# A change to a kernel

A Trainium2 kernel in raw Bass. Each change is traced through the code before it is run; then its result is given, and at the end why.

## The inputs

From the reference program:

~~~python
D_MODEL = 1024
BATCH = 1
SEQ = 512
DEPTH = 1
RMS_EPS = 1e-6
NEG_INF = -1e30
S5_WIDTH = D_MODEL // 2
S5_GROUP = 16
S5_GROUPS = S5_WIDTH // S5_GROUP
S5_STATE = 64
N_Q_HEADS = 16
N_KV_HEADS = 4
HEAD_DIM = 64
Q_PER_KV = N_Q_HEADS // N_KV_HEADS
WINDOW = 128
ATTN_BLOCK = 128
N_BUCKETS = 32
MAX_DISTANCE = 128
PEER_HEADS = 8
PEER_KEY_DIM = 128
N_SUB_KEYS = 128
N_EXPERTS = N_SUB_KEYS * N_SUB_KEYS
PEER_TOPK = 16
PEER_TOKEN_BLOCK = 128
Q_WIDTH = N_Q_HEADS * HEAD_DIM
KV_WIDTH = N_KV_HEADS * HEAD_DIM
GATE_WIDTH = 2 * D_MODEL
IN_WIDTH = S5_WIDTH + Q_WIDTH + 2 * KV_WIDTH + GATE_WIDTH
D_MIX = D_MODEL
NSA_HEADS = 8
NSA_KV_HEADS = 2
NSA_WIDTH = NSA_HEADS * HEAD_DIM
KV_W = NSA_KV_HEADS * HEAD_DIM
CONV_GROUPS = 8
CONV_WIDTH = D_MIX - NSA_WIDTH
CONV_K = 3
CMP_BLK = 32
CMP_STRIDE = 16
SEL_BLK = 64
SEL_TOPN = 8
WINDOW_2 = 512
Q_BLK = 64
FORCE_SCORE = 1e4
REL_BUCKETS = 32
REL_MAX_DIST = 128
PEER_NKEYS = 128
PEER_EXPERTS = PEER_NKEYS * PEER_NKEYS
EPS = 1e-6
def setup_inputs(seed=0):
    out = dict(first_inputs(seed))
    for name, value in second_inputs(seed + 1).items():
        if name != "x":
            out[name + "_2"] = value
    return out
def setup_inputs(seed=0):
    import zlib
    import numpy as np
    out = dict(_drawn_inputs(seed))
    spreads = {}
    factors = {'ln1_g': 7.381,
     'b_gate': 8.0,
     's5_lambda_re': 64.0,
     's5_lambda_im': 3.021,
     's5_log_step': 3.048,
     's5_b_re': 4.052,
     's5_b_im': 4.129,
     's5_c_re': 4.071,
     's5_c_im': 4.059,
     'q_norm_g': 8.0,
     'k_norm_g': 8.0,
     'rel_bias_table': 5.583,
     'attn_sinks': 8.0,
     'ln2_g': 8.0,
     'peer_w_query': 3.349,
     'peer_sub_keys': 3.357,
     'peer_u': 3.693,
     'peer_v': 3.346,
     'ln_mix_g_2': 2.737,
     'ln_ffn_g_2': 22.581,
     'cmp_pe_k_2': 29.893,
     'cmp_pe_v_2': 25.86,
     'norm_attn_g_2': 38.182,
     'norm_conv_g_2': 39.208,
     'b_mod_2': 3.212,
     'rel_table_2': 3.02}
    for name, (base, spread) in spreads.items():
        noise = np.random.default_rng([zlib.crc32(name.encode()), seed]).standard_normal(out[name].shape)
        drawn = base * np.exp(spread * noise) if base else spread * noise
        out[name] = __import__('jax').numpy.asarray(drawn.astype(out[name].dtype))
    for name, factor in factors.items():
        out[name] = (out[name] * factor).astype(out[name].dtype)
    return out
~~~

## The kernel

This version passes the check below. Parts that the changes do not touch are left out, as marked.

~~~python
import math
from contextlib import ExitStack
import numpy as np
import concourse.bass as bass
from concourse import mybir
from concourse.alu_op_type import AluOpType as ALU
ACT = mybir.ActivationFunctionType
F32 = mybir.dt.float32
U32 = mybir.dt.uint32
AXX = mybir.AxisListType.X
NT = 4
# ... lines 12 to 25 stand in the diff
    def __getattr__(self, name):
        return lambda *a, **k: self
class Book:
# ... lines 29 to 31 left out
    def put(self, mark, sem, value):
        assert mark not in self.now, mark
# ... lines 34 to 54 left out
    def wait_own(self):
        self.until(*self.last)
    def wait_ge(self, *mark):
        if self.book.known:
            self.until(*self.book.known[mark])
# ... lines 60 to 68 left out
def build(nc, A, out, act_counts):
    ctx = ExitStack()
    with ctx:
# ... lines 72 to 78 left out
        def carve(base, start, *shape, dt=F32):
            n = int(np.prod(shape))
            ap = base[:, start:start + n]
            if dt != F32:
                ap = ap.bitcast(dt)
            if len(shape) == 2:
                ap = ap.rearrange("p (a b) -> p a b", b=shape[1])
            if len(shape) == 3:
                ap = ap.rearrange("p (a b c) -> p a b c", b=shape[1], c=shape[2])
            return ap, start + n
        def bc(ap, shape):
            return ap.broadcast_to(shape)
        ps_all = ctx.enter_context(nc.psum_tensor("ps", [128, 8, 512], F32))
        PS = [ps_all[:, i, :] for i in range(8)]
# ... lines 93 to 95 left out
        def P3(bank, n=4):
# ... lines 97 to 104 left out
        idx = sb("idx", [128, 2, 128], U32)
        gate = sb("gate", [128, 2, 128])
# ... lines 107 to 115 left out
        gt2 = sb("gt2", [128, D])
        finr = sb("finr", [128, D])
# ... lines 118 to 123 left out
        rowA = sb("rowA", [128, D])
        rowB = sb("rowB", [128, D])
        big = sb("big", [128, 5120])
        pers = sb("pers", [128, 13312])
# ... lines 128 to 134 stand in the diff
        qgc, kgc, dcol = cols[:, 8:9], cols[:, 9:10], cols[:, 10:14]
        lnm, ngc, ccol = cols[:, 16:24], cols[:, 24:32], cols[:, 32:40]
# ... lines 137 to 139 left out
        Ec, o = carve(pers, o, 16, 128)
        Es, o = carve(pers, o, 16, 128)
        bias1, o = carve(pers, o, 16, 256)
        kT1, o = carve(pers, o, 2, 512)
        v1, o = carve(pers, o, 2, 256)
        BT, o = carve(pers, o, 8, 128)
        CT, o = carve(pers, o, 32, 32)
# ... lines 147 to 156 left out
        sq, o = carve(big, o, 1024)
        b0, o = carve(big, o1 + 512, 4, 128)
        b1, o = carve(big, o, 4, 128)
        b2, o = carve(big, o, 4, 128)
# ... lines 161 to 166 left out
        mx1, nm1, sm1 = cols2[:, 20:36], cols2[:, 36:52], cols2[:, 52:68]
        sc1 = gt2[:, :].rearrange("p (a b) -> p a b", a=4)
# ... lines 169 to 190 stand in the diff
        q2, o = carve(big, o, 512)
        zz, o2 = carve(big, o, 512)
        kwv, o = carve(big, o2, 288)
        cw, o = carve(big, o, 3, 512)
        c1, o = carve(big, o, 512)
        blk_, o = carve(big, o2, 2, 32, 16)
        hraw, o = carve(big, o, 2, 64)
        hk, o = carve(big, o, 2, 8)
        pc, o = carve(big, o, 8, 32)
        vbd, o = carve(big, o, 2, 256)
        ptc, o = carve(big, o, 2, 128)
        sc2, o = carve(big, o2, 2, 512)
        PT2, o = carve(big, o, 2, 512)
        tmp2, o = carve(big, o, 512)
# ... lines 205 to 211 left out
        rsc2 = finr[:, :]
        bmod = [finr[:, 256:1024].rearrange("p (b c) -> p b c", c=128),
# ... lines 214 to 221 stand in the diff
            r = {"halves": halves}
            r["s2"], p = carve(base, o, 256)
            r["cand"], p = carve(base, p, 16, 16)
            r["oh"], o = carve(base, o, 2, 16, 16)
            for nm, shape, dt in (("vals", (2, 16), F32), ("ixu", (2, 16), U32), ("ixf", (2, 16), F32),
# ... lines 227 to 232 stand in the diff
            r = {}
            r["oh"], o = carve(base, o0, w)
            r["mk"], o = carve(base, o, w)
# ... lines 236 to 242 stand in the diff
        ctm, o = carve(rflat, o, 32, 32)
        ea, o = carve(rflat, o, 16, 64)
        assert o <= 3328
        mrow = [finr[:, 0:128], finr[:, 128:256]]
        first = [carve(rflat, 512 * k, 4, 128)[0] for k in range(3)]
# ... lines 248 to 269 left out
            return first if n == 0 else (b0, b1, b2)
        def mods_of(n, g):
# ... lines 272 to 279 stand in the diff
            def dot(s):
                n, k = divmod(s, 128)
# ... lines 282 to 290 left out
            def wmul(n):
                V.stage("wmul")
                V.wait_ge("gelu", n)
                V.wait_ge("gate", n, 7)
# ... lines 295 to 326 left out
            def slots(x):
                back = V.here
                while V.slot < x and V.slot < END:
                    c = V.slot
                    V.slot += 1
                    n, k = divmod(c, 128)
                    if c < NSLOT:
# ... lines 334 to 340 stand in the diff
                    if k == LAG - 128 + 5 and n >= 6:
                        finish2(n - 2)
                V.stage(back)
            def pace(n, part, f=0.0):
                slots(place(n, part, f))
            def tt(out, a_, b_, op):
                return v.tensor_tensor(out, a_, b_, op)
# ... lines 348 to 360 left out
            def setup1():
# ... lines 362 to 369 left out
                C2 = float(np.float32(2 * math.pi - C1))
                C3 = 2 * math.pi - C1 - C2
                for which, turn_ in (("sn", 0.0), ("cs", 0.25)):
# ... lines 373 to 379 left out
                    chained(lambda: v.scalar_tensor_tensor(w2, w1, -C3, w2, ALU.mult, ALU.add))
# ... lines 381 to 388 stand in the diff
                V(tt(w0, magc, cs, ALU.mult))
# ... lines 390 to 416 left out
                while n < 128:
                    ac = bc(Ec[:, :, n - 1:n], [128, 16, n])
                    as_ = bc(Es[:, :, n - 1:n], [128, 16, n])
# ... lines 420 to 426 left out
                V(v.memset(hst, 0.0))
# ... lines 428 to 443 stand in the diff
                rstd(n, "n", 0, D)
                V(ts(xr[:, :], hres[:, i, :], st[:, 0:1], None, ALU.mult, None), ("xr", n))
                pace(n, "norm", 0.5)
                V.stage("norm")
                if n:
                    V.wait_ge("scores", n - 1)
                for hh in range(2):
                    V.wait_ge("xr_t", n, hh)
                    V.wait_ge("cols")
                    V(tt(xT[:, 4 * hh:4 * hh + 4, :], P3(hh), bc(g1c[:, 4 * hh:4 * hh + 4].unsqueeze(2), [128, 4, 128]),
                         ALU.mult), ("xT", n, hh))
            def gate_logits(n, b):
                g_ = gt[:, 512 * (b - 4):512 * (b - 3)]
                V.stage("win")
                V.wait_ge("win", n, b)
# ... lines 459 to 520 left out
            def att_scores(n, g, step):
# ... lines 522 to 524 left out
                V.wait_ge("a_sc", n, g)
# ... lines 526 to 585 left out
            def att_pt(n, g):
                s0 = 128 if n == 0 else 0
                V.stage("att")
                V.wait_ge("a_tr", n, g)
# ... lines 590 to 632 left out
            def branch1(n):
# ... lines 634 to 666 left out
                for b in range(2):
# ... lines 668 to 670 left out
                    V.wait_ge("wout", n, b)
# ... lines 672 to 684 left out
            def route(n):
                i, blk, b = n % 4, n // 4, n % 2
# ... lines 687 to 718 left out
            def gates(n, h):
                R = RB[n // 4]
                V.stage("top")
                V.wait_ge("g_exp", n, h)
                V(v.reciprocal(R["zs"][:, h:h + 1], R["zs"][:, h:h + 1]))
                chained(lambda: ts(gate[:, n % 2, 16 * h:16 * h + 16], R["best"][:, h, :], R["zs"][:, h:h + 1], None,
                                   ALU.mult, None), ("gate", n, h))
            def top(n, h, pause=None):
                R, b = RB[n // 4], n % 2
                vals, ixu, ixf, cand, best, pos = [R[k] for k in ("vals", "ixu", "ixf", "cand", "best", "pos")]
                pij, pf, oh, ee, nb = [R[k] for k in ("pij", "pf", "oh", "ee", "nb")]
                V.stage("top")
                if h == 0:
                    V.wait_ge("sS", n, 3)
                for k in range(2):
                    top16(R["halves"][h // 4][:, 2 * (h % 4) + k, :], R["s2"][:, 0:128], vals[:, k, :], ixu[:, k, :])
                chained(lambda: v.tensor_copy(ixf, ixu))
                V(tt(cand, bc(vals[:, 0, :].unsqueeze(2), [128, 16, 16]), bc(vals[:, 1, :].unsqueeze(1), [128, 16, 16]),
                     ALU.add))
                if pause:
                    pace(*pause)
                    V.stage("top")
                V.wait_own()
                top16(cand.rearrange("p a b -> p (a b)"), R["s2"], best[:, h, :], pos)
                V(ts(nb[:, h:h + 1], best[:, h, 0:1], -1.0, None, ALU.mult, None), ("g_nb", n, h))
                V.wait_own()
                V(ts(pij[:, 0, :], pos, 4, None, ALU.logical_shift_right, None))
                V(ts(pij[:, 1, :], pos, 15, None, ALU.bitwise_and, None))
                chained(lambda: v.tensor_copy(pf, pij))
                V.wait_ge("iot")
                chained(lambda: tt(oh, bc(pf.unsqueeze(3), [128, 2, 16, 16]), iob, ALU.is_equal))
                chained(lambda: tt(oh, oh, bc(ixf.unsqueeze(2), [128, 2, 16, 16]), ALU.mult))
                chained(lambda: v.tensor_reduce(ee, oh, AXX, ALU.add))
                if n and h == 0:
                    V.wait_ge("idxT_t", n - 1)
                chained(lambda: v.scalar_tensor_tensor(idx[:, b, 16 * h:16 * h + 16], ee[:, 0, :], 128.0, ee[:, 1, :],
                                                       ALU.mult, ALU.add), ("idx", n, h))
                V(v.scalar_tensor_tensor(idxf[:, 16 * h:16 * h + 16], ee[:, 0, :], 128.0, ee[:, 1, :],
                                         ALU.mult, ALU.add), ("idxf", n, h))
                if h:
                    gates(n, h - 1)
            def norm2(n):
                i = n - 4
                V.stage("norm")
                rstd(n, "n", 0, D)
                V(ts(xr[:, :], hres[:, i, :], st[:, 0:1], None, ALU.mult, None), ("xr", n))
                pace(n, "norm", 0.5)
                V.stage("norm")
# ... lines 767 to 772 left out
                          *([("xT", n, hh)] if j == 3 else []))
# ... lines 774 to 784 stand in the diff
                    if b == 0:
                        V(v.tensor_copy(q2.rearrange("p (r g d) -> p g r d", g=2, d=64),
                                        PS[4].rearrange("p (g r d) -> p g r d", g=2, r=4)), ("we", n, 0))
                    if b == 3:
                        V(v.tensor_copy(zz, PS[5]), ("we", n, 3))
                    if b == 4:
                        chained(lambda: tt(zz, zz, PS[4], ALU.mult), ("we", n, 4))
            def conv2(n):
                i = n - 4
                pace(n, "conv", 0.0)
                V.stage("conv")
# ... lines 796 to 805 left out
                pace(n, "conv", 0.5)
                V.stage("conv")
                V.wait_ge("q2_t", n)
# ... lines 809 to 816 stand in the diff
                nc_ = 8 * i + 7
                n0 = 0 if i == 0 else 8 * i - 1
                nn = nc_ - n0
                pace(n, "cmp", 0.0)
                V.stage("cmp")
# ... lines 822 to 827 left out
                V.wait_own()
# ... lines 829 to 835 stand in the diff
                          *([("c_blk", n, isk)] if g else []))
                pace(n, "cmp", 0.4)
                V.stage("cmp")
                V.wait_ge("c_k", n)
                V(v.tensor_copy(kcc[:, n0:nc_], PS[3][:, 0:nn]), ("kcc", n))
# ... lines 841 to 846 left out
                                        PS[2 + g][32 * r_:32 * r_ + 32, 128:192]), *([("vbd", n)] if g * r_ == 3 else []))
# ... lines 848 to 863 stand in the diff
                V.stage("cmp")
                V.wait_ge("c_exp", n)
                V(v.tensor_reduce(sm2[:, 0:8], pcv, AXX, ALU.add), *([] if i == 0 else [("c_p", n)]))
                if i == 0:
                    V.wait_ge("rmask")
                    V(ts(pcv, pcv, rmask[:, 0:1], None, ALU.mult, None), ("c_p", n))
# ... lines 870 to 872 left out
                pace(n, "cmp", 0.8)
                V.stage("cmp")
# ... lines 875 to 878 left out
                V(tt(o3, PS[2].rearrange("p (h d) -> p h d", d=64), bc(sm2[:, 0:8].unsqueeze(2), [128, 8, 64]),
                     ALU.mult), ("c_end", n))
# ... lines 881 to 886 stand in the diff
                    hb_, c = h % 2, k
                    V.stage("att")
# ... lines 889 to 895 stand in the diff
                    if k % 2:
                        V.stage("att")
                        V.wait_ge("a_tr", n, k)
                        if k >= 2:
                            V.wait_ge("a_pv", n, k - 2)
                        V(v.tensor_copy(PT2[:, 1, 0:Wk], PS[3][:, 0:Wk]), ("a_pt", n, k))
                def ends(br):
                    V.stage("att")
                    V.wait_ge("a_ex", n, 8 * br + 7)
                    sl = sm2[:, 8 + 8 * br:16 + 8 * br]
                    V(v.reciprocal(sl, sl))
# ... lines 907 to 921 left out
            def wout2(n):
# ... lines 923 to 941 left out
                for b in range(2):
# ... lines 943 to 946 left out
                    V.wait_ge("wout", n, b)
# ... lines 948 to 950 left out
            for n in range(4):
# ... lines 952 to 969 left out
                for h in range(2):
                    pace(n, "top", h / 2)
                    top(n, h, (n, "top", h / 2 + 0.25))
                pace(n, "top", 1.0)
            for n in range(4, 8):
# ... lines 975 to 978 left out
                win2(n)
                conv2(n)
                cmp2(n)
# ... lines 982 to 992 stand in the diff
            Q = Loads(S)
            def act(out, in_, f, **kw):
                return a.activation(out, in_, f, **kw)
            def gelu(n):
                sl = aw[:, n % 2, :]
                S.stage("gelu")
                S.wait_ge("dot", 128 * n + 127)
                S(act(sl, sl, ACT.Gelu if n < 4 else ACT.Gelu_apprx_tanh), ("gelu", n))
# ... lines 1001 to 1054 left out
            def pace(n, part, f=0.0):
                slots(place(n, part, f))
# ... lines 1057 to 1072 left out
            def norm(n):
# ... lines 1074 to 1082 left out
            def gates(n, h):
                R = RB[n // 4]
                S.stage("top")
                S.wait_ge("g_nb", n, h)
                S(act(R["best"][:, h, :], R["best"][:, h, :], ACT.Exp, bias=R["nb"][:, h:h + 1],
                      accum_out=R["zs"][:, h:h + 1]), ("g_exp", n, h))
            def win1(n):
                for b in range(8):
# ... lines 1091 to 1095 left out
                    S.wait_ge("win", n, b)
# ... lines 1097 to 1121 left out
            def mid1(n):
                s0 = 128 if n == 0 else 0
                for g in range(4):
# ... lines 1125 to 1133 left out
                    S.wait_ge("a_tr", n, g)
# ... lines 1135 to 1160 left out
            def route(n):
                i = n % 4
                halves = RB[n // 4]["halves"]
# ... lines 1164 to 1181 left out
                for p in range(4):
                    hv_ = halves[p % 2].rearrange("p (h k) c -> p h k c", k=2)
                    S(act(hv_[:, :, p // 2, :], P3(p), ACT.Copy), ("sS", n, p))
                pace(n, "route", 1.0)
            def mod_out(b):
                S.stage("mod")
                S.wait_ge("mod_e", b)
                Q(a.dma_start(modd[b:b + 1, :].rearrange("o (j c) -> (o j) c", c=128), mrow[b % 2][0:128:32, :]),
                  "modo%d" % (b % 2), ("modo", b))
            def win2(n):
# ... lines 1192 to 1199 stand in the diff
                        S.wait_ge("win", n, b)
                    if b == 1:
                        S(act(bk, p, ACT.Copy), ("we", n, 1))
                    if b == 2:
                        S(act(kwv[:, 0:256], p[:, 0:256], ACT.Copy), ("kwv", n))
                        S(act(gg, p[:, 256:280], ACT.Sigmoid), ("we", n, 2), ("we_g", n))
                    if b == 5:
                        S(act(cm, p, ACT.Copy), ("we", n, 5))
            def cmp2(n):
                i = n - 4
                nc_ = 8 * i + 7
                n0 = 0 if i == 0 else 8 * i - 1
# ... lines 1212 to 1222 left out
                pace(n, "cmp", 0.3)
                S.stage("cmp")
                for isk in (1, 0):
                    S.wait_ge("c_ht", n, isk)
                    src = PS[3 - isk][0:64, 64:80].rearrange("p (g b) -> p g b", g=2)[:, :, 0:nn]
                    dst = hk[0:64, :, 0:nn] if isk else hv[0:64, :, n0:nc_]
                    S(act(dst, src, ACT.Gelu_apprx_tanh), ("c_h", n, isk))
                pace(n, "cmp", 0.7)
                S.stage("cmp")
                S.wait_ge("c_sub", n)
                S(act(pc[:, :, 0:nc_], pc[:, :, 0:nc_], ACT.Exp), ("c_exp", n))
# ... lines 1234 to 1242 stand in the diff
                              accum_out=sm2[:, 8 + k:9 + k]), ("a_ex", n, k))
                    if k >= 2 and k % 2 == 0:
                        S.wait_ge("a_tr", n, k - 2)
                        if k >= 4:
                            S.wait_ge("a_pv", n, k - 4)
                        S(act(PT2[:, 0, 0:Wk], PS[2][:, 0:Wk], ACT.Copy), ("a_pt", n, k - 2))
            def wout2(n):
                pace(n, "wout", 0.0)
                S.stage("wout")
# ... lines 1252 to 1257 left out
            for n in range(4):
# ... lines 1259 to 1268 left out
                route(n)
                for h in range(2):
                    pace(n, "top", h / 2 + 0.25)
                    gates(n, h)
                pace(n, "top", 1.0)
            for n in range(4, 8):
                norm(n)
                win2(n)
                cmp2(n)
# ... lines 1278 to 1287 stand in the diff
        def tensor_program(t):
            T = Lane("t", t, sems, book)
# ... lines 1290 to 1306 left out
            def banks_free(n):
                if n < 8:
                    T.wait_ge("xT", n, 1)
                    T.wait_ge("sS", n - 1, 3)
                else:
                    T.wait_ge("sS", 7, 3)
# ... lines 1313 to 1347 left out
            def slots(x):
                back = T.here
                while T.slot < x and T.slot < END:
                    c = T.slot
                    T.slot += 1
# ... lines 1353 to 1359 stand in the diff
                    if k == LAG - 128 + 2 and n >= 2:
                        permute(n - 2)
                T.stage(back)
            def pace(n, part, f=0.0):
                slots(place(n, part, f))
# ... lines 1365 to 1369 left out
            def project(n, name, lhsT, part, f0, f1, *first, after={}):
                mine = [u for u in units if u[0] == n and u[1] == name]
                for k, (_, _, b, u, nk, _, _, nn, _) in enumerate(mine):
# ... lines 1373 to 1387 left out
                    if 4 * u + 4 == nk and b in after:
# ... lines 1389 to 1405 stand in the diff
                T.wait_ge("xr", n)
                if n:
                    T.wait_ge("sS", n - 1, 3)
                for hh in range(2):
                    turn([xr[:, 128 * (4 * hh + j):128 * (4 * hh + j) + 128] for j in range(4)], hh, ("xr_t", n, hh))
                pace(n, "norm", 0.9)
            def turn_u(n):
                T.stage("qk")
                T.wait_ge("we", n, 0)
                if n == 0:
                    T.wait_ge("bias_lv", 1)
# ... lines 1417 to 1555 left out
            def route(n):
# ... lines 1557 to 1597 left out
            def cmp2(n):
                i = n - 4
                nc_ = 8 * i + 7
                n0 = 0 if i == 0 else 8 * i - 1
# ... lines 1602 to 1650 left out
            def att2(n):
                i = n - 4
                Wk = 128 * (i + 1)
                def sc_(k):
                    br, h = divmod(k, 8)
                    g, r_ = h // 4, h % 4
                    T.stage("att")
                    if k == 0:
                        T.wait_ge("ksT", n)
# ... lines 1660 to 1665 stand in the diff
                def tr_(k):
                    T.stage("att")
# ... lines 1668 to 1670 left out
                    turn([sc2[:, k % 2, 128 * j:128 * j + 128] for j in range(i + 1)], 2 + k % 2, ("a_tr", n, k))
                def pv_(k):
                    br, h = divmod(k, 8)
                    g = h // 4
                    T.stage("att")
# ... lines 1676 to 1692 left out
            def wout2(n):
                pace(n, "wout", 0.2)
                T.stage("wout")
# ... lines 1696 to 1699 left out
                project(n, "wout", xk, "wout", 0.5, 1.0, ("onT", n, 0), ("onT", n, 1), ("a_acc", n, 0), ("a_acc", n, 1))
            for n in range(4):
# ... lines 1702 to 1711 stand in the diff
                    project(0, "win", xk, "win", 0.0, 1.0, ("xT", 0, 0), ("xT", 0, 1),
# ... lines 1713 to 1717 left out
                route(n)
                pace(n, "top", 1.0)
            for n in range(4, 8):
                norm(n)
                project(n, "win", xk, "win", 0.0, 1.0, ("xT", n, 0), ("xT", n, 1), ("q_e", n - 1, 1))
# ... lines 1723 to 1726 left out
                route(n)
                pace(n, "top", 1.0)
            slots(END)
        def gpsimd_program(p):
            G = Lane("p", p, sems, book)
            Q = Loads(G)
            G.wait_ge("bias_lv", 0)
# ... lines 1734 to 1744 stand in the diff
            G.wait_ge("bias_d", 1)
            for f, (kind, s) in enumerate(fetches):
                n, k = divmod(s, 128)
                tab = A[("peer_u" if kind == "u" else "peer_v") + ("" if n < 4 else "_2")][0]
                if kind == "u":
                    G.wait_ge("idx", n, k // 16)
# ... lines 1751 to 1756 left out
                Q(p.indirect_dma_start(out=ring[:, f % RING, :], out_offset=None, in_=tab,
                                       in_offset=bass.IndirectOffsetOnAxis(ap=ix, axis=0)),
                  "ring%d" % (f % RING), ("fetch", f))
        def sync_program(s):
            Y = Lane("s", s, sems, book)
            Q = Loads(Y)
            def load(dst, src, *mark):
                Q(s.dma_start(dst, src), "_".join(str(m) for m in mark), mark)
            def unit(k):
                n, name, b, u, nk, key, c0, nn, at = units[k]
                if k >= NWS:
                    Y.wait_ge("unit_used", k - NWS)
# ... lines 1769 to 1775 stand in the diff
                load(B["mk"][0:nh, :], A["k_mask" + sfx], "bias_mk", blk)
            def extra(k):
                n, name, b, u = units[k][0:4]
                if n < 4 and (name, b, u) == ("win", 2, 0):
                    if n:
                        Y.wait_ge("h", n - 1, 1)
                    Q(s.dma_start(gt, A["b_gate"][0].unsqueeze(0).broadcast_to([128, 2048])), "gt", ("gt", n))
                if (n, name, b, u) == (2, "win", 4, 0):
                    for q in range(12):
                        Y.wait_ge("modo", q)
# ... lines 1786 to 1789 left out
                if (n, name, b, u) == (4, "win", 3, 0):
                    Y.wait_ge("X", 3)
                    load(rowA[:, :], A["ln_ffn_g_2"].broadcast_to([128, D]), "lnf")
                    Y.wait_ge("h", 3, 1)
                    load(w1k, A["k_w1k"], "w1k")
                    load(w1v, A["k_w1v"], "w1v")
                    load(w2k, A["k_w2k"], "w2k")
                    load(w2v, A["k_w2v"], "w2v")
                    load(pek, A["k_pek"], "pek")
# ... lines 1799 to 1813 stand in the diff
                    load(skT[:, :, :], A["k_sk2"], "skT", 1)
                    Y.wait_ge("gate", 3, 7)
                    load(rowB[:, :], modr[3:4, :].broadcast_to([128, 1024]), "modrow", 3)
                    load(gt2[:, :], modr[5:6, :].broadcast_to([128, 1024]), "modrow", 5)
                if (n, name, b, u) == (5, "win", 0, 0):
                    Y.wait_ge("rowA", 1)
                    load(finr[:, :], A["ln_final_g_2"].unsqueeze(0).broadcast_to([128, D]), "finr")
            load(hres[:, 0, :], A["x"][0, 0:128, :], "x", 0)
# ... lines 1822 to 1829 stand in the diff
            for k in range(2, NWS):
                unit(k)
            load(BT[:, :, :], A["k_s5b"], "BT")
            load(snk, A["attn_sinks"].broadcast_to([128, 16]), "snk")
            load(iot[:, :], A["k_iota"], "iot")
            load(rmask[:, :], A["k_rmask"], "rmask")
            for k in range(2):
                load(bmod[k], A["k_bmod"][:, k, :, :], "bmod", k)
            load(shm[:, :, :], A["k_shift"], "shm")
            load(skT[:, :, :], A["k_sk1"], "skT", 0)
            load(rowA[:, :], A["ln2_g"].broadcast_to([128, D]), "rowA", 0)
# ... lines 1841 to 1869 left out
def _bucket(dist):
    d = np.maximum(dist, 1).astype(np.float32)
    large = 16 + (np.log(d / 16) / math.log(8) * 16).astype(np.int32)
    return np.where(dist < 16, np.maximum(dist, 0), np.minimum(large, 31))
def _constants():
    c = {"k_ident": np.eye(128, dtype=np.float32)}
    sh = np.zeros((128, 4, 128), np.float32)
# ... lines 1877 to 1881 left out
                sh[128 + t - back, 2 + k, t] = 1
# ... lines 1883 to 1893 stand in the diff
def kernel(**inputs):
# ... lines 1895 to 1897 left out
    I = {k: np.asarray(v) for k, v in inputs.items()}
    arr = _constants()
    for k in ("x", "b_gate", "rel_bias_table", "attn_sinks", "ln2_g", "peer_u", "peer_v", "ln_ffn_g_2",
              "conv_w_2", "peer_u_2", "peer_v_2", "rel_table_2", "ln_final_g_2"):
# ... lines 1902 to 1937 left out
    for nm, k in (("k_sk1", "peer_sub_keys"), ("k_sk2", "peer_keys_2")):
        arr[nm] = I[k][0].transpose(1, 3, 0, 2).reshape(128, 8, 128)
    for nm, k in (("k_w1k", "cmp_wk1_2"), ("k_w1v", "cmp_wv1_2")):
        w = I[k][0].reshape(32, 64, 64).transpose(1, 0, 2)
        arr[nm] = np.concatenate([w, w], 0)
    for nm, k in (("k_w2k", "cmp_wk2_2"), ("k_w2v", "cmp_wv2_2")):
        arr[nm] = np.concatenate([I[k][0]] * 2, 0)
    for nm, k in (("k_pek", "cmp_pe_k_2"), ("k_pev", "cmp_pe_v_2")):
        arr[nm] = np.concatenate([I[k][0].T] * 2, 0)
    A, maps = {}, {}
    for k, a in arr.items():
        a = np.ascontiguousarray(a)
        maps["in_" + k] = a
        A[k] = nc.dram_tensor("in_" + k, a.shape, mybir.dt.from_np(a.dtype), kind="ExternalInput").ap()
# ... lines 1952 to 1955 left out
~~~

## The check

Each version is built for the chip and then run in the instruction-level simulator with its race detector on. The run must end, and the outputs must be finite and agree with the reference within bounds. A version can fail by a data race, a semaphore race, a deadlock, NaN or inf, wrong values, a read of memory that it has not written, or a refusal by the build. The simulator fills memory that was never written with NaN and refuses most reads of bytes that still belong to an earlier tile.

## Change 1, to the kernel above

~~~diff
--- before.py
+++ after.py
@@ -12,14 +12,13 @@
 NEG = -1e30
 D = 1024
 W1 = 384
-W2 = 640
 RING = 8
 NWS = 4
 NSLOT = 1024
 LAG = 136
 END = NSLOT + LAG + 8
 L1_PARTS = (("norm", 4), ("win", 24), ("qk", 6), ("mid", 46), ("branch", 22), ("route", 12), ("top", 14))
-L2_PARTS = (("norm", 5), ("win", 23), ("conv", 5), ("cmp", 10), ("att", 24), ("wout", 7), ("route", 8), ("top", 46))
+L2_PARTS = (("norm", 5), ("win", 27), ("conv", 5), ("cmp", 13), ("att", 40), ("wout", 10), ("route", 14), ("top", 14))
 class Blank:
     def then_inc(self, sem, by):
         return self
@@ -128,7 +127,7 @@
         rflat = ring[:, :, :].rearrange("p a b -> p (a b)")
         iob = bc(iot[:, :].unsqueeze(1).unsqueeze(1), [128, 2, 16, 16])
         L1d = nc.dram_tensor("L1d", [16, 16, W1], F32, kind="Internal").ap()
-        L2d = nc.dram_tensor("L2d", [8, 16, W2], F32, kind="Internal").ap()
+        L2d = nc.dram_tensor("L2d", [8, 16, W1], F32, kind="Internal").ap()
         modd = nc.dram_tensor("modd", [12, 512], F32, kind="Internal").ap()
         modr = modd.rearrange("(a b) c -> a (b c)", b=2)
         g1c = cols[:, 0:8]
@@ -169,22 +168,22 @@
         PT1 = rowB[:, :].rearrange("p (a b) -> p a b", a=4)
         pair = ps_all[:, 2:4, :].rearrange("p b (h z c) -> p z h b c", h=2, z=2)
         o = 0
-        bias2, o = carve(pers, o, 8, 512)
+        bias2, o = carve(pers, o, 8, 256)
         w1k, o = carve(pers, o, 32, 64)
         w1v, o = carve(pers, o, 32, 64)
         w2k, o = carve(pers, o, 64)
         w2v, o = carve(pers, o, 64)
         pek, o = carve(pers, o, 32)
         pev, o = carve(pers, o, 32)
-        kcT, o = carve(pers, o, 512)
-        vcT, o = carve(pers, o, 512)
+        kcT, o = carve(pers, o, 144)
+        vcT, o = carve(pers, o, 144)
         ksT, o = carve(pers, o, 2, 512)
         vsn, o = carve(pers, o, 4, 256)
         kcc, o = carve(pers, o, 32)
         hv, o = carve(pers, o, 2, 32)
         zprev, o = carve(pers, o, 512)
         gt1, o = carve(pers, o, 1024)
-        assert o <= 13312, o
+        at_route = o
         o1r, o = carve(big, 0, 512)
         cm, o = carve(big, o, 512)
         bk, o = carve(big, o, 512)
@@ -214,8 +213,8 @@
                 xn[:, 1, 0:768].rearrange("p (b c) -> p b c", c=128)]
         def route_bufs(blk):
             if blk:
-                sS, o = carve(big, 0, 16, 128)
-                halves, base = [sS[:, 0:8, :], sS[:, 8:16, :]], big
+                sS, o = carve(pers, at_route, 16, 128)
+                halves, base = [sS[:, 0:8, :], sS[:, 8:16, :]], pers
             else:
                 halves = [x[:, :].rearrange("p (a b) -> p a b", b=128) for x in (fin, gt2)]
                 base, o = rowB, 0
@@ -227,6 +226,7 @@
                                   ("best", (8, 16), F32), ("pos", (16,), U32), ("pij", (2, 16), U32),
                                   ("pf", (2, 16), F32), ("ee", (2, 16), F32), ("nb", (8,), F32), ("zs", (8,), F32)):
                 r[nm], o = carve(base, o, *shape, dt=dt)
+            assert o <= (13312 if blk else D), o
             return r
         RB = [route_bufs(0), route_bufs(1)]
         def bias_bufs(base, o0, w):
@@ -236,7 +236,7 @@
             r["tb"], o = carve(base, o, 16)
             r["lv"], o = carve(base, o, w)
             return r
-        BB = [bias_bufs(rflat, 3328, W1), bias_bufs(rflat, 4608, W2)]
+        BB = [bias_bufs(rflat, 3328, W1), bias_bufs(rflat, 4608, W1)]
         prm, o = carve(rflat, 0, 4, 16)
         tmp1, o = carve(rflat, o, 12, 16)
         craw, o = carve(rflat, o, 32, 32)
@@ -272,8 +272,10 @@
             return [u for u in mods[n] if (u - mods[n][0]) * 4 // len(mods[n]) == g] if n < 2 else []
         def mods_ended(n, g):
             return [u // 2 for u in mods_of(n, g) if u % 2]
-        def shifted(copies, w, heads, keys, a):
-            return bass.AP(tensor=copies.tensor, offset=127 - 16 * a, ap=[[w - 1, 16], [16 * w, heads], [1, keys]])
+        def shifted(copies, heads, a):
+            return bass.AP(tensor=copies.tensor, offset=127 - 16 * a, ap=[[W1 - 1, 16], [16 * W1, heads], [1, 256]])
+        def index_slot(n):
+            return 13 if n < 3 else 18
         book = Book()
         def vector_program(v):
             V = Lane("v", v, sems, book)
@@ -334,7 +336,7 @@
                         dot(c)
                     if k == 1 and 1 <= n <= 8:
                         wmul(n - 1)
-                    if k == 14 and n < 8:
+                    if k == index_slot(n) + 1 and n < 8:
                         indices(n)
                     if k == LAG - 128 + 3 and n >= 2:
                         finish(n - 2)
@@ -381,8 +383,8 @@
                     if turn_:
                         chained(lambda: ts(w2, w2, math.pi / 2, None, ALU.add, None))
                     chained(lambda: ts(w2, w2, 3.1415925, -3.1415925, ALU.min, ALU.max), ("s_arg", which))
-                make_bias(0, 16, W1)
-                make_bias(1, 8, W2)
+                make_bias(0, 16)
+                make_bias(1, 8)
                 V.stage("setup")
                 V.wait_ge("s_cs")
                 V.wait_ge("s_mag")
@@ -428,16 +430,11 @@
                 V(v.memset(Z[:, :, :], 0.0), ("zero",))
                 V.wait_ge("snk")
                 V.wait_own()
-            def make_bias(blk, nh, w):
+            def make_bias(blk, nh):
                 B = BB[blk]
-                a = min(512, w)
                 V.wait_ge("bias_mm", blk)
                 V.wait_ge("bias_mk", blk)
-                V(tt(B["lv"][0:nh, 0:a], PS[0][0:nh, 0:a], B["mk"][0:nh, 0:a], ALU.add),
-                  *([("bias_lv", blk)] if w <= 512 else []))
-                if w > 512:
-                    V(tt(B["lv"][0:nh, 512:w], PS[1][0:nh, 0:w - 512], B["mk"][0:nh, 512:w], ALU.add),
-                      ("bias_lv", blk))
+                V(tt(B["lv"][0:nh, :], PS[0][0:nh, 0:W1], B["mk"][0:nh, :], ALU.add), ("bias_lv", blk))
             def norm1(n):
                 i = n
                 V.stage("norm")
@@ -774,11 +771,12 @@
             def win2(n):
                 for b in range(6):
                     pace(n, "win", b / 6)
-                    if n == 4:
-                        top(3, 2 + b, (4, "win", (2 * b + 0.7) / 12))
+                    top(n - 1, 2 + b, (n, "win", (2 * b + 0.7) / 12))
                     pace(n, "win", (2 * b + 1) / 12)
-                    if n == 4 and b == 5:
-                        gates(3, 7)
+                    if b == 5:
+                        gates(n - 1, 7)
+                    if n == 8:
+                        continue
                     V.stage("win")
                     if b in (0, 3, 4):
                         V.wait_ge("win", n, b)
@@ -809,8 +807,12 @@
                 V(ts(xT[:, 0:4, :], P3(0), 0.125, None, ALU.mult, None), ("qT2", n))
                 V.wait_ge("kv_t", n)
                 sl = slice(128 * i, 128 * i + 128)
-                V(v.tensor_copy(kcT[:, sl], PS[1][:, 0:128]))
-                V(v.tensor_copy(vcT[:, sl], PS[1][:, 128:256]))
+                if i:
+                    V(v.tensor_copy(kcT[:, 0:16], kcT[:, 128:144]))
+                    V(v.tensor_copy(vcT[:, 0:16], vcT[:, 128:144]))
+                    V.wait_own()
+                V(v.tensor_copy(kcT[:, 16:144], PS[1][:, 0:128]))
+                V(v.tensor_copy(vcT[:, 16:144], PS[1][:, 128:256]))
                 V(v.tensor_copy(ksT[:, :, sl], PS[1][:, 256:512].rearrange("p (a b) -> p a b", a=2)), ("ksT", n))
             def cmp2(n):
                 i = n - 4
@@ -829,7 +831,7 @@
                 for src, pe_, isk in ((kcT, pek, 1), (vcT, pev, 0)):
                     for g in range(2):
                         half = src[64 * g:64 * g + 64, :]
-                        win = bass.AP(tensor=half.tensor, offset=half.offset + 16 * n0,
+                        win = bass.AP(tensor=half.tensor, offset=half.offset + (0 if i else 16),
                                       ap=[list(half.ap[0]), [1, 32], [16, nn]])
                         V(tt(blk_[64 * g:64 * g + 64, isk, :, 8 * g:8 * g + nn], win,
                              bc(pe_[64 * g:64 * g + 64, :].unsqueeze(2), [64, 32, nn]), ALU.add),
@@ -848,16 +850,19 @@
                 V(v.memset(pc, 0.0))
                 pace(n, "cmp", 0.6)
                 V.stage("cmp")
-                u0 = 415 - 128 * i
+                u0 = 159 - 128 * i
+                far = max(0, -u0 // 16 + 1) if u0 < 0 else 0
                 pcv = pc[:, :, 0:nc_]
                 V.wait_ge("c_sc", n)
                 V.wait_ge("bias", 1)
                 V.wait_own()
                 for g in range(2):
-                    bcm = bass.AP(tensor=bias2.tensor, offset=bias2.offset + u0 + 2048 * g,
-                                  ap=[list(bias2.ap[0]), [512, 4], [16, nc_]])
-                    V(tt(pcv[:, 4 * g:4 * g + 4, :],
-                         PS[2 + g][:, 0:128].rearrange("p (a b) -> p a b", a=4)[:, :, 0:nc_], bcm, ALU.add))
+                    bcm = bass.AP(tensor=bias2.tensor, offset=bias2.offset + u0 + 16 * far + 1024 * g,
+                                  ap=[list(bias2.ap[0]), [256, 4], [16, nc_ - far]])
+                    raw = PS[2 + g][:, 0:128].rearrange("p (a b) -> p a b", a=4)
+                    if far:
+                        V(v.tensor_copy(pcv[:, 4 * g:4 * g + 4, 0:far], raw[:, :, 0:far]))
+                    V(tt(pcv[:, 4 * g:4 * g + 4, far:nc_], raw[:, :, far:nc_], bcm, ALU.add))
                 chained(lambda: v.tensor_reduce(mx2, pcv, AXX, ALU.max))
                 chained(lambda: tt(pcv, pcv, bc(mx2.unsqueeze(2), [128, 8, nc_]), ALU.subtract), ("c_sub", n))
                 pace(n, "cmp", 0.7)
@@ -881,6 +886,7 @@
             def att2(n):
                 i = n - 4
                 Wk = 128 * (i + 1)
+                far = 128 * max(0, i - 1)
                 t3 = tmp2.rearrange("p (h d) -> p h d", d=64)
                 def bias_max(k):
                     br, h = divmod(k, 8)
@@ -889,7 +895,9 @@
                     V.wait_ge("a_sc", n, k)
                     if k >= 2:
                         V.wait_ge("a_tr", n, k - 2)
-                    V(tt(sc2[:, hb_, 0:Wk], PS[hb_][:, 0:Wk], bias2[:, h, 384 - 128 * i:512], ALU.add), ("a_sb", n, k))
+                    V(tt(sc2[:, hb_, far:Wk], PS[hb_][:, far:Wk], bias2[:, h, 256 - Wk + far:256], ALU.add), ("a_sb", n, k))
+                    if far:
+                        V.wait_ge("a_far", n, k)
                     chained(lambda: v.tensor_reduce(nm2[:, c:c + 1], sc2[:, hb_, 0:Wk], AXX, ALU.max))
                     chained(lambda: ts(nm2[:, c:c + 1], nm2[:, c:c + 1], -1.0, None, ALU.mult, None), ("a_nm", n, k))
                 def turned(k):
@@ -982,11 +990,11 @@
                 att2(n)
                 wout2(n)
                 route(n)
-                for h in range(8):
-                    pace(n, "top", h / 8)
-                    top(n, h, (n, "top", h / 8 + 0.0625))
-                gates(n, 7)
+                for h in range(2):
+                    pace(n, "top", h / 2)
+                    top(n, h, (n, "top", h / 2 + 0.25))
                 pace(n, "top", 1.0)
+            win2(8)
             slots(END)
         def scalar_program(a):
             S = Lane("a", a, sems, book)
@@ -1192,8 +1200,9 @@
                 for b in range(6):
                     pace(n, "win", b / 6)
                     pace(n, "win", (2 * b + 1) / 12)
-                    if n == 4:
-                        gates(3, 2 + b)
+                    gates(n - 1, 2 + b)
+                    if n == 8:
+                        continue
                     S.stage("win")
                     p = PS[4 + b % 2]
                     if b in (1, 2, 5):
@@ -1234,9 +1243,18 @@
             def att2(n):
                 i = n - 4
                 Wk = 128 * (i + 1)
+                far = 128 * max(0, i - 1)
+                def far_scores(k):
+                    S.wait_ge("a_sc", n, k)
+                    if k >= 2:
+                        S.wait_ge("a_tr", n, k - 2)
+                    S(act(sc2[:, k % 2, 0:far], PS[k % 2][:, 0:far], ACT.Copy), ("a_far", n, k))
                 for k in range(18):
                     pace(n, "att", k / 19)
                     S.stage("att")
+                    for kf in ((0, 1) if k == 0 else (k + 1,)):
+                        if far and kf < 16:
+                            far_scores(kf)
                     if k < 16:
                         S.wait_ge("a_nm", n, k)
                         S(act(sc2[:, k % 2, 0:Wk], sc2[:, k % 2, 0:Wk], ACT.Exp, bias=nm2[:, k:k + 1],
@@ -1278,10 +1296,11 @@
                 att2(n)
                 wout2(n)
                 route(n)
-                for h in range(8):
-                    pace(n, "top", h / 8 + 0.0625)
+                for h in range(2):
+                    pace(n, "top", h / 2 + 0.25)
                     gates(n, h)
                 pace(n, "top", 1.0)
+            win2(8)
             slots(END)
             for n in range(4, 8):
                 S.wait_ge("out", n)
@@ -1353,7 +1372,7 @@
                     n, k = divmod(c, 128)
                     if k == 2 and 1 <= n <= 8:
                         turn_weights(n - 1)
-                    if k == 13 and n < 8:
+                    if k == index_slot(n) and n < 8:
                         turn_indices(n)
                     if LAG < c <= NSLOT + LAG:
                         vmm(c - LAG - 1)
@@ -1389,17 +1408,13 @@
                         after[b]()
             def xk(k):
                 return xT[:, k, :]
-            def make_bias(blk, nh, w):
+            def make_bias(blk, nh):
                 B = BB[blk]
-                a = min(512, w)
                 T.stage("bias")
                 T.wait_ge("bias_oh", blk)
                 T.wait_ge("bias_tb", blk)
-                r = t.matmul(PS[0][0:nh, 0:a], B["tb"][0:32, 0:nh], B["oh"][0:32, 0:a], start=True, stop=True)
-                if w > 512:
-                    r = t.matmul(PS[1][0:nh, 0:w - 512], B["tb"][0:32, 0:nh], B["oh"][0:32, 512:w], start=True,
-                                 stop=True)
-                T(r, ("bias_mm", blk))
+                T(t.matmul(PS[0][0:nh, 0:W1], B["tb"][0:32, 0:nh], B["oh"][0:32, :], start=True, stop=True),
+                  ("bias_mm", blk))
             def norm(n):
                 pace(n, "norm", 0.3)
                 T.stage("norm")
@@ -1660,6 +1675,8 @@
                         T.wait_ge("c_end", n)
                     if k >= 2:
                         T.wait_ge("a_sb", n, k - 2)
+                        if i >= 2:
+                            T.wait_ge("a_far", n, k - 2)
                     r = t.matmul(PS[k % 2][:, 0:Wk], xT[64 * g:64 * g + 64, r_, :], ksT[64 * g:64 * g + 64, br, 0:Wk],
                                  start=True, stop=True, tile_position=(64 * g, 0))
                     T(r, ("a_sc", n, k))
@@ -1702,10 +1719,10 @@
                 norm(n)
                 if n == 0:
                     T.wait_ge("xT", 0, 0)
-                    make_bias(0, 16, W1)
+                    make_bias(0, 16)
                     T.wait_ge("xT", 0, 1)
                     T.wait_ge("bias_lv", 0)
-                    make_bias(1, 8, W2)
+                    make_bias(1, 8)
                 if n:
                     project(n, "win", xk, "win", 0.0, 1.0, ("xT", n, 0), ("xT", n, 1), ("q_e", n - 1, 1))
                 else:
@@ -1734,11 +1751,11 @@
             lv = BB[0]["lv"][0:16, 0:W1]
             Q(p.dma_start(L1d, bc(lv.unsqueeze(1), [16, 16, W1])), "bias_d0", ("bias_d", 0))
             G.wait_ge("bias_lv", 1)
-            lv = BB[1]["lv"][0:8, 0:W2]
-            Q(p.dma_start(L2d, bc(lv.unsqueeze(1), [8, 16, W2])), "bias_d1", ("bias_d", 1))
+            lv = BB[1]["lv"][0:8, 0:W1]
+            Q(p.dma_start(L2d, bc(lv.unsqueeze(1), [8, 16, W1])), "bias_d1", ("bias_d", 1))
             G.wait_ge("bias_d", 0)
             for a in range(8):
-                Q(p.dma_start(bias1[16 * a:16 * a + 16, :, :], shifted(L1d, W1, 16, 256, a)), "bias0",
+                Q(p.dma_start(bias1[16 * a:16 * a + 16, :, :], shifted(L1d, 16, a)), "bias0",
                   *([("bias", 0)] if a == 7 else []))
             G.wait_ge("s_y", 0, 3)
             G.wait_ge("bias", 0)
@@ -1769,7 +1786,7 @@
                 src = A["k_wmod" if name == "mod" else "k_wu%d" % (n // 4)]
                 src = src[at:at + 512 * nn].rearrange("(p k n) -> p k n", p=128, n=nn)
                 Q(s.dma_start(wsl[:, k % NWS, :, 0:nn], src), "w%d" % (k % NWS), ("unit", k))
-            def bias_tables(blk, tab, nh, sfx, w):
+            def bias_tables(blk, tab, nh, sfx):
                 B = BB[blk]
                 load(B["oh"][0:32, :], A["k_oh" + sfx], "bias_oh", blk)
                 load(B["tb"][0:32, 0:nh], tab, "bias_tb", blk)
@@ -1799,15 +1816,12 @@
                     load(pev, A["k_pev"], "pev")
                 if n >= 4 and (name, b, u) == ("win", 4, 0):
                     Y.wait_ge("h", n - 1, 1)
-                    if n > 4:
-                        Y.wait_ge("idx", n - 1, 7)
-                        Y.wait_ge("gate", n - 1, 7)
                     Q(s.dma_start(cw, A["conv_w_2"][0, :, 0, :].unsqueeze(0).broadcast_to([128, 3, 512])), "cw",
                       ("cw", n))
                 if (n, name, b, u) == (4, "wout", 0, 0):
                     Y.wait_ge("bias_d", 1)
                     for a in range(8):
-                        Q(s.dma_start(bias2[16 * a:16 * a + 16, :, :], shifted(L2d, W2, 8, 512, a)), "bias1",
+                        Q(s.dma_start(bias2[16 * a:16 * a + 16, :, :], shifted(L2d, 8, a)), "bias1",
                           *([("bias", 1)] if a == 7 else []))
                     load(gt1, modr[2:3, :].broadcast_to([128, 1024]), "modrow", 2)
                     Y.wait_ge("scores", 3)
@@ -1822,8 +1836,8 @@
             load(cols[:, 0:54], A["k_cols"], "cols")
             load(ident[:, :], A["k_ident"], "ident")
             load(prm[:, :, :], A["k_s5p"], "prm")
-            bias_tables(0, A["rel_bias_table"], 16, "1", W1)
-            bias_tables(1, A["rel_table_2"], 8, "2", W2)
+            bias_tables(0, A["rel_bias_table"], 16, "1")
+            bias_tables(1, A["rel_table_2"], 8, "2")
             unit(0)
             unit(1)
             load(craw[:, :, :], A["k_s5c"], "craw")
@@ -1883,11 +1897,13 @@
     c["k_shift"] = sh
     c["k_iota"] = np.tile(np.arange(16, dtype=np.float32), (128, 1))
     c["k_rmask"] = (np.arange(128) >= 31).astype(np.float32)[:, None]
-    for nm, w, nh, top, lim in (("1", W1, 16, 255, 128), ("2", W2, 8, 511, 512)):
-        dist = top - np.arange(w)
+    for nm, w, nh, lim in (("1", W1, 16, 128), ("2", W1, 8, 512)):
+        dist = 255 - np.arange(w)
         ok = (dist >= 0) & (dist < lim)
         oh = np.zeros((32, w), np.float32)
         oh[_bucket(dist)[ok], np.arange(w)[ok]] = 1
+        if nm == "2":
+            oh[31] -= 1
         c["k_oh" + nm] = oh
         c["k_mask" + nm] = np.tile(np.where(ok, 0, NEG).astype(np.float32), (nh, 1))
     return c
~~~

### Trace

1. The hunks in order.
- Constants: W2 goes. L2_PARTS becomes 5+27+5+13+40+10+14+14 = 128 slots.
- L2d shrinks to [8,16,384].
- In `pers`, bias2 becomes 8x256 and kcT/vcT become 144 columns. `at_route` is recorded, and route buffers for block 1 move from `big` to `pers`. BB[1] gets width 384.
- `shifted` loses its width arguments, and `index_slot` is 13 or 18 (V one later).
- `make_bias` is one PS[0] matmul and one add.
- `win2` runs top/gates for n-1 at every n, plus `win2(8)`.
- conv2 rolls kcT/vcT. cmp2 uses new offsets and `far`.
- att2: V adds bias to near columns, S copies far columns (`a_far`), T waits on it.
- Two of the sync waits before `cw` go. The host table gets `oh[31] -= 1`.

2. Space in `pers`, in fp32 elements: bias2 2048, w1k 4096, w1v 6144, w2k/w2v 6272, pek/pev 6336, kcT 6480, vcT 6624, ksT 7648, vsn 8672, kcc 8704, hv 8768, zprev 9280, gt1 10304. Route: sS to 12352, and oh (over s2 and cand) to 12864. The small buffers are 32+32+32+128+16+32+32+32+8+8 = 352, to 13216. The limit is 13312, so 96 elements (384 bytes) remain. Block 0 ends at 864, under 1024. BB[0] ends at 3328+384+384+16+384 = 4496, and BB[1] starts at 4608. Both asserts hold.

3. Do the moved layer-2 buffers overwrite live layer-1 data? w1k now lies over Es and w1v over bias1. Their loads follow `Y.wait_ge("h", 3, 1)`, the end of layer 1's last output projection. bias2 and gt1 load later on the same sequencer, after that wait. The route area is first written in S's `route(4)`, later still.

4. Bias index. Partition p = 16a+r reads L2d column 127-p+u, so distance = 255-(127-p+u) = 128+p-u. For p=127, u=0 the column is 0, and for p=0, u=255 it is 382, below 384. In att2, u = 256-Wk+j gives distance p+128i-j, as needed. Slices for i=0,1,2,3 start at 128, 0, 0 (far 128), 0 (far 256), with lengths 128, 256, 256, 256, equal to Wk-far.

5. Far keys get no bias. Is that right? At i=2, j=127 the distance is at least 129. `_bucket` gives 31 for every distance above about 112. `oh[31] -= 1` subtracts table row 31 from every column, so far bias is exactly zero and near bias is relative. A per-head constant leaves softmax unchanged, and no sink is visible in layer 2. Masked columns hold NEG minus a small number. The 512 limit is never reached at 512 tokens.

6. cmp2 offsets. u0 is 159, 31, -97, -225. far is 0, 0, 97//16+1 = 7, 225//16+1 = 15. Starts are 159, 31, 15, 15, with counts 7, 15, 16, 16, and the last index is 255 each time. Distance is p+128i-31-16c. At i=2, c=6 it is p+129, bucket 31. The head step is 256 and the group step 1024, matching 4x256. The copy fills 0:far, and the chained reduce waits for V's last instruction.

7. kcT. For i>=1 the window starts at token 128i-16, column 0, and the last element read is 16*7+31 = 143. For i=0 the offset is 16, and 16+96+31 = 143, so unwritten columns 0:16 are not read. The tail copy reads 128:144, then `V.wait_own()`, then the overwrite. The reader of the new columns is V itself, after the `V.wait_own()` kept in cmp2. Source and destination of the tail copy are disjoint.

8. Heads 2 to 7 during the next win. V runs `top(n-1, 2+b)` and S runs `gates(n-1, 2+b)`, the order n=4 already had. `top` h waits `g_exp` of h-1, while S waits `g_nb` of h. That cannot cycle. S overwrites `halves` in `route(n)` only after `gates(n-1,7)`, whose `g_nb` follows V's reads. `big` is free for q2 and zz because the route buffers left it, which also accounts for the two removed `cw` waits. At n=8, T projects nothing and V and S both `continue`. `wmul(7)` sits at slot 1025, and `gates(7,7)` is issued before it. The body of `place` is left out, n=8 included.

9. Index slot. V writes `idxf` of head 7 at win fraction 10.7/12: for n=3 formerly 5+20.5 = 25.5 into the parts, now 29.1, so 3.6 later. T's and V's index slots move by 5, for n>=3, exactly the n whose heads finish in a layer-2 win. T's win bank 4 finishes near 27.5 instead of 24.2, also 3.3 later. For n=3 the margin grows, and n<3 is unchanged.

10. make_bias. Both tables use PS[0]. T keeps `T.wait_ge("bias_lv", 0)` before the second matmul, and the V add follows `bias_mm`. 384 columns fit one bank.

11. att2 far copy, data hazards. S writes sc2[:, k%2, 0:far] after `a_tr` k-2, and its own exp of k-2 came earlier. V writes disjoint columns, waits `a_far` before the max, and S's exp waits `a_nm`. T's next score in that bank waits both `a_sb` and `a_far` of k-2. Bytes are ordered.

12. Can the waits cycle? S at step k first waits `a_sc` of k+1, then exps k, then copies transposes of k-2. If T issued `pv_(k-2)` before `sc_(k+1)`, an even k would lock. If T's pv trails by three, pv(k-3) needs only S step k-1, and no cycle exists. T's loop is in left-out lines. The `k / 19` pacing fits nineteen T steps, hence a lag of three, but the printed code does not settle it.

13. PSUM banks. V reads PS[k%2][far:Wk] after `a_sc` and `a_tr`, and S reads PS[k%2][0:far] after the same two. V's wait on `a_far` comes after its read. So for n=6 and 7 both may read one bank and quadrant together. The Trainium skill's PSUM page says any two engines on one bank and quadrant collide, reads against reads included. On silicon this is a real hazard. In a race detector that orders conflicting bytes, two disjoint reads carry no conflict. Whether this check models read-read bank conflicts is not shown.

14. Weighing. Arithmetic, space and the byte hazards close. The riskiest new access is S's copy beside V's add. Its data is closed by `V.wait_ge("a_far", n, k)` and T's matching wait, while the shared-bank read stays open. The fault met first, if any, would be that bank conflict at n=6, k=0, and behind it a deadlock if T's pv lag were two. The forecast leans to a pass, with the bank conflict the main doubt.

Verdict before the run: it passes the check (chance of passing: 66 in 100).

### Result

The version failed with a data race.

~~~text
PsumBankConflict: PSUM bank conflict (core 0): Activation READ(ps) and the earlier DVE READ(ps) both use PSUM bank 0, partitions 0-31, and nothing orders them: the earlier instruction is DVE instruction #3780 and engine Activation is only synchronized with DVE instructions through #3775.
Prior Instruction I-5588 : DVE TensorTensor wait:S[t_att]>=145 out=[dt.float32@big_set+2688:[[5120, 128], [1, 256]]] in=[dt.float32@ps_set+128:[[4096, 128], [1, 256]], dt.float32@pers_set:[[13312, 128], [1, 256]]] op=AluOpType.add  update:S[v_att]++1
Current Instruction I-8346 : ACT Activation wait:S[t_att]>=145 out=[dt.float32@big_set+2560:[[5120, 128], [1, 128]]] in=[dt.float32@ps_set:[[4096, 128], [1, 128]], 0, 1, 0] func=ActivationFunctionType.Copy  update:S[a_att]++1
~~~

## Trying a fix

Step 13 found this: the DVE add I-5588 reads `ps_set+128`, the Activation copy I-8346 reads `ps_set`, both behind `t_att` 145 in bank 0. This repair orders the reads: placing V's `a_far` wait before its add does so without adding a wait to S.

~~~diff
--- before.py
+++ after.py
@@ -896,7 +896,7 @@
                     if k >= 2:
                         V.wait_ge("a_tr", n, k - 2)
-                    V(tt(sc2[:, hb_, far:Wk], PS[hb_][:, far:Wk], bias2[:, h, 256 - Wk + far:256], ALU.add), ("a_sb", n, k))
                     if far:
                         V.wait_ge("a_far", n, k)
+                    V(tt(sc2[:, hb_, far:Wk], PS[hb_][:, far:Wk], bias2[:, h, 256 - Wk + far:256], ALU.add), ("a_sb", n, k))
                     chained(lambda: v.tensor_reduce(nm2[:, c:c + 1], sc2[:, hb_, 0:Wk], AXX, ALU.max))
                     chained(lambda: ts(nm2[:, c:c + 1], nm2[:, c:c + 1], -1.0, None, ALU.mult, None), ("a_nm", n, k))
~~~

S's copy now completes before V's add reads the bank, and T refills it only after `a_sb` and `a_far`. The copy needs `a_sc` and an earlier `a_tr`, never the same step's `a_sb`, so the move makes no cycle; no space or count changes. The race may have hidden a deadlock if T's left-out loop trails by two, or a slot-order fault in the moved heads. A pass is likelier. Chance of passing: 77 in 100.

The patched version passed the check.

The pass confirms that ordering the two reads was the repair, and that neither the feared deadlock nor a fault in the moved heads appears in this check; the patched version was not run on a chip. The patch cures the fault and keeps S's early copy. It gives up V's add running beside that copy. T's own `a_far` wait is now implied by `a_sb`, harmlessly. The other hunks passed only together.

## Why change 1 failed

The rule that decides the case is in the Trainium skill's PSUM page: two engines on one bank and quadrant at once collide, reads against reads included, even at disjoint columns. Before the change V's add alone read the whole score row. By that page a chip would be harmed whenever the reads overlap: error 1004 and mostly wrong data in the readers.

The trace in hindsight. Step 13 found the exact pair and then misjudged it. It said that "two disjoint reads carry no conflict" in a detector of conflicting bytes, and left open whether the check models bank conflicts. Yet the page that the step cites counts reads against reads as collisions, and the check runs with its race detector on. With no wait from either read to the other, and n = 6 and 7 both reaching it, the printed lines were enough to make a failure by a data race the likelier forecast.

Step 11's "Bytes are ordered" was right for bytes but not the test for PSUM. Step 14 lists the collision as an open doubt and still leans to a pass.

Step 12's possible deadlock is settled by the run, not by the printed lines. The patched version keeps S's early wait on `a_sc` of k + 1 and all of the `a_far` waits, and it ran to the end, so the suspected cycle does not arise. T's loop is left out, and "nineteen T steps" was a guess from S's `k / 19`. Recounting steps 2, 4, 6 and 9 gives the same numbers.

To carry over. When two of TensorE, ScalarE and VectorE touch one PSUM bank and quadrant, check for a wait or chain of waits that orders one engine's access to that bank and quadrant before the other's, even if both only read and their columns are disjoint. A wait placed after the second engine's own read does not order that read.
